# A change to a kernel

A Trainium2 kernel in Tile. Each change is traced through the code before it is run; then its result is given, and at the end why.

## The inputs

From the reference program:

~~~python
D_MODEL = 2048
BATCH = 1
SEQ = 256
DEPTH = 2
HEAD_DIM = 128
N_MIX_HEADS = D_MODEL // HEAD_DIM
N_MIXERS = 4
GROUP_HEADS = N_MIX_HEADS // N_MIXERS
GROUP_W = GROUP_HEADS * HEAD_DIM
MIX_W = N_MIXERS * GROUP_W
BLOCK_Q = 128
ROPE_THETA = 500000.0
FOX_HEADS = GROUP_HEADS
MLA_HEADS = GROUP_HEADS
MLA_Q_RANK = 384
MLA_KV_RANK = 256
MLA_NOPE = 128
MLA_ROPE = 64
MLA_V = 128
SGU_GROUPS = GROUP_HEADS
SGU_CH = HEAD_DIM
SGU_CHUNK = 128
DIFF_HEADS = GROUP_HEADS
DIFF_D = HEAD_DIM // 2
DIFF_ROT = DIFF_D // 4
MEM_LEN = 256
CROSS_HEADS = 4
CROSS_HEAD_DIM = 128
CROSS_W = CROSS_HEADS * CROSS_HEAD_DIM
FFN_HIDDEN = ((8 * D_MODEL // 3 + 255) // 256) * 256
EPS = 1e-6
IN_SIZES = (GROUP_W, GROUP_W, GROUP_W, FOX_HEADS,
            MLA_Q_RANK, MLA_KV_RANK, MLA_ROPE,
            2 * GROUP_W,
            GROUP_W, GROUP_W, GROUP_W)
N_IN = 3 * GROUP_W + FOX_HEADS + MLA_Q_RANK + MLA_KV_RANK + MLA_ROPE + 2 * GROUP_W + 3 * GROUP_W
F32 = jnp.float32
~~~

The reference program's inputs, by name, type and shape:

~~~text
x: float32 [1, 256, 2048]
mem: float32 [1, 256, 2048]
positions: int32 [1, 256]
g_mix: float32 [2, 2048]
w_in: float32 [2, 2048, 4804]
b_f: float32 [2, 4]
g_cq: float32 [2, 384]
g_ckv: float32 [2, 256]
w_uq: float32 [2, 384, 768]
w_ukv: float32 [2, 256, 1024]
sgu_ln_g: float32 [2, 512]
sgu_ln_b: float32 [2, 512]
w_s: float32 [2, 4, 128, 128]
b_s: float32 [2, 4, 128]
lam_q1: float32 [2, 64]
lam_k1: float32 [2, 64]
lam_q2: float32 [2, 64]
lam_k2: float32 [2, 64]
g_diff: float32 [2, 128]
w_o: float32 [2, 2048, 2048]
g_mem: float32 [2048]
g_cross: float32 [2, 2048]
w_cq: float32 [2, 2048, 512]
w_ck: float32 [2, 2048, 512]
w_cv: float32 [2, 2048, 512]
w_co: float32 [2, 512, 2048]
g_ffn: float32 [2, 2048]
w_gate: float32 [2, 2048, 5632]
w_up: float32 [2, 2048, 5632]
w_down: float32 [2, 5632, 2048]
g_final: float32 [2048]
~~~

## The kernel

This version passes the check below. Parts that the changes do not touch are left out, as marked.

~~~python
import math
from collections import deque
from contextlib import ExitStack
import numpy as np
import concourse.bass as bass
import concourse.tile as tile
from concourse import mybir
from concourse.masks import make_identity
F32 = mybir.dt.float32
F32R = mybir.dt.float32r
I32 = mybir.dt.int32
AF = mybir.ActivationFunctionType
ALU = mybir.AluOpType
AX = mybir.AxisListType
PSUM = bass.MemoryType.PSUM
P = 128
T = 2
S = T * P
D = 2048
L = 2
EPS = 1e-6
NC = 4
NEG = -3.0e38
FFN = 5632
NCH = FFN // 512
COLS = dict(
# ... lines 27 to 29 left out
SLOTS = 21
AHEAD = 3
LEAD = 8
O_ORDER = [4, 5, 6, 7, 12, 13, 14, 15, 0, 1, 2, 3, 8, 9, 10, 11]
RAWS = 4
POOLED = ("wco", "wo", "cq", "fk", "fv")
PI_LO = float(np.nextafter(np.float32(np.pi), np.float32(0)))
MAGIC = 1.5 * 2.0 ** 23
def _two_pi_parts():
    def cut(v, bits):
        m, e = math.frexp(v)
        return math.ldexp(math.floor(m * 2 ** bits), e - bits)
    c1 = cut(2 * math.pi, 12)
    c2 = cut(2 * math.pi - c1, 12)
    c3 = float(np.float32(2 * math.pi - c1 - c2))
    return c1, c2, c3
def _freqs():
    f = [500000.0 ** (-i / r) for r in (64, 16) for i in range(0, r, 2)]
    return np.broadcast_to(np.array(f, np.float64).astype(np.float32), (P, 40)).copy()
class Task:
    def __init__(self, gen, deps=()):
        self.gen, self.done, self.deps = gen, False, deps
    def step(self):
        if not self.done:
            try:
                next(self.gen)
            except StopIteration:
                self.done = True
    def drain(self):
        for t in self.deps:
            t.drain()
        while not self.done:
            self.step()
class Until:
    def __init__(self, task, cond):
        self.task, self.cond = task, cond
    def drain(self):
        while not self.cond():
            self.task.step()
class Split:
    def __init__(self, n):
        self.parts, self.tasks, self.lazy = [None] * n, [[] for _ in range(n)], None
        self.late = None
    def prepare(self, k):
        if self.lazy is not None:
            self.lazy[k].drain()
    def need(self, k):
        for t in self.tasks[k // 4]:
            t.drain()
        if self.late is not None and k >= 2:
            self.late.drain()
    def hi(self, k):
        return self.parts[k // 4][0][:, k % 4, :]
    def lo(self, k):
        return self.parts[k // 4][1][:, k % 4, :]
class Group:
    def __init__(self, name, blocks, ncols, xs, turned, done, ks=None, last=False, begin=None, hold=0):
        self.name, self.blocks, self.ncols, self.xs, self.turned, self.done = name, blocks, ncols, xs, turned, done
        self.ks = list(range(sum(k for _, k in blocks))) if ks is None else ks
        self.last, self.begin, self.hold = last, begin, hold
        self.ps = None
class Unit:
    def __init__(self, group, block, k0, n, i):
        self.group, self.block, self.k0, self.n, self.i = group, block, k0, n, i
class Block:
    def __init__(self, src, cols):
        self.src, self.cols, self.raw = src, cols, None
class Kernel:
    def __init__(self, ctx, tc, a, out):
        self.tc, self.nc, self.a, self.out = tc, tc.nc, a, out
        pool = lambda n, b, **k: ctx.enter_context(tc.tile_pool(name=n, bufs=b, **k))
        self.const = pool("const", 1)
        self.xpool = pool("xpool", 1)
        self.raw = pool("raw", RAWS)
        self.whl = pool("whl", 5)
        self.slots = pool("slots", SLOTS)
# ... lines 106 to 111 left out
    def slot(self, name, dtype=F32, shape=(P, 4, 256)):
        return self.slots.tile(list(shape), dtype, tag="slot", name=name)
    def split_tile(self, name):
        return (self.slot(name + "_hi", F32R), self.slot(name + "_lo", F32R))
    def bank(self, name):
        return self.psa.tile([P, 512], F32, tag="att", name=name)
    def tbank(self, name):
        return self.pst.tile([P, 512], F32, tag="tp", name=name)
    def sm(self, name, n, bufs=None):
        return self.small.tile([P, n], F32, tag=f"sm_{name}", name=name, bufs=bufs)
    def soon(self, gen, deps=()):
        t = Task(gen, deps)
        self.urgent.append(t)
        return t
    def later(self, gen):
        def f():
            yield
            yield from gen
        t = Task(f())
        self.background.append(t)
        return t
    @staticmethod
    def wait(*tasks):
        while not all(t.done for t in tasks):
            yield
    def step(self):
        for t in list(self.urgent):
            t.step()
        self.urgent = [t for t in self.urgent if not t.done]
        for t in list(self.background)[:2]:
            t.step()
        self.background = deque(t for t in self.background if not t.done)
    def high(self, src, hi, scale=None):
        if scale is None:
            self.nc.scalar.copy(hi, src)
        else:
            self.nc.scalar.activation(hi, src, AF.Identity, bias=0.0, scale=scale)
    def low(self, src, hi, lo, scale=None, eng=None):
        if scale is None:
            (eng or self.nc.vector).tensor_tensor(out=lo, in0=src, in1=hi.bitcast(F32), op=ALU.subtract)
        else:
            self.nc.vector.scalar_tensor_tensor(out=lo, in0=src, scalar=scale, in1=hi.bitcast(F32), op0=ALU.mult, op1=ALU.subtract)
    def split(self, src, hi, lo, scale=None, eng=None):
        self.high(src, hi, scale)
        self.low(src, hi, lo, scale, eng)
    def split_turned(self, tv, part, j0, gains):
        n = tv.shape[1]
        for i in range(n):
            self.high(tv[:, i, :], part[0][:, j0 + i, :], gains[:, i : i + 1])
        for i in range(n):
            self.low(tv[:, i, :], part[0][:, j0 + i, :], part[1][:, j0 + i, :], gains[:, i : i + 1])
    def drive(self, groups):
        units, held = [], []
        for g in groups:
            i, own = 0, []
            for src, kper in g.blocks:
                b = Block(src, kper * g.ncols)
                step = 1 if not units and not own else 1024 // g.ncols if g.ncols in (256, 512) else 2
                for k0 in range(0, kper, step):
                    n = min(step, kper - k0)
                    own.append(Unit(g, b, k0, n, i))
                    i += n
            if g.hold:
# ... lines 175 to 179 left out
        for i, u in enumerate(units):
            while ready < min(len(units), i + 1 + AHEAD):
                self.convert(units[ready])
                ready += 1
            if u.i == 0 and u.group.begin is not None:
                u.group.begin()
            if u.group.last and u.i >= len(u.group.ks) - LEAD:
                if u.i == len(u.group.ks) - LEAD:
                    for t in range(T):
                        for v in units[i:]:
                            self.multiply_natural(v, [t])
                        u.group.done(u.group.ps, t)
                continue
            if u.group.turned:
# ... lines 194 to 196 left out
            if u.i + u.n == len(u.group.ks):
                u.group.done(u.group.ps)
            self.step()
    def convert(self, u):
        nc, b, nw = self.nc, u.block, u.n * u.group.ncols
        at = self.blocks_.index(b)
        while self.fetched < min(len(self.blocks_), at + RAWS):
            f = self.blocks_[self.fetched]
            f.raw = self.raw.tile([P, 2048], F32, tag="raw", name="raw")
            if self.fetched in self.with_block:
                for i, c in enumerate(range(0, f.cols, nw // u.n)):
                    self.with_block[self.fetched](i)
                    nc.sync.dma_start(f.raw[:, c : c + nw // u.n], f.src[:, c : c + nw // u.n])
            else:
                nc.sync.dma_start(f.raw[:, : f.cols], f.src)
            self.fetched += 1
        for i in range(u.n):
            u.group.xs.prepare(u.group.ks[u.i + i])
        u.hi = self.whl.tile([P, 1024], F32R, tag="whi", name="whi")
        u.lo = self.whl.tile([P, 1024], F32R, tag="wlo", name="wlo")
        self.split(b.raw[:, u.k0 * u.group.ncols : u.k0 * u.group.ncols + nw], u.hi[:, :nw], u.lo[:, :nw], eng=nc.gpsimd if u.group.name in POOLED and u.i % 4 == 0 else None)
    def operands(self, u):
        g = u.group
        if g.ps is None:
            if g.last:
                g.ps = [self.bank(g.name) for _ in range(T)]
            else:
                w = self.psw.tile([P, 2, 512], F32, tag="w", name=g.name)
                g.ps = [w[:, i, :] for i in range(2)]
        for i in range(u.n):
            g.xs.need(g.ks[u.i + i])
            yield u.i + i, g.ks[u.i + i], u.hi[:, i * g.ncols : (i + 1) * g.ncols], u.lo[:, i * g.ncols : (i + 1) * g.ncols]
    def multiply_natural(self, u, ts):
        g, mm = u.group, self.nc.tensor.matmul
        for i, k, wh, wl in self.operands(u):
            for t in ts:
                o = g.ps[t][:, : g.ncols]
                xh, xl = g.xs.hi(k)[:, t * P : (t + 1) * P], g.xs.lo(k)[:, t * P : (t + 1) * P]
                mm(o, xh, wh, start=(i == 0), stop=False)
                mm(o, xh, wl, start=False, stop=False)
                mm(o, xl, wh, start=False, stop=(i == len(g.ks) - 1))
    def multiply_turned(self, u):
        g, mm = u.group, self.nc.tensor.matmul
        nj = g.ncols // P
        for i, k, wh, wl in self.operands(u):
            for j in range(nj):
                o = g.ps[j // 2][:, (j % 2) * S : (j % 2 + 1) * S]
                end = i == len(g.ks) - 1 and (j % 2 == 1 or j == nj - 1)
                h, l = wh[:, j * P : (j + 1) * P], wl[:, j * P : (j + 1) * P]
                mm(o, h, g.xs.hi(k), start=(i == 0 and j % 2 == 0), stop=False)
                mm(o, h, g.xs.lo(k), start=False, stop=False)
                mm(o, l, g.xs.hi(k), start=False, stop=end)
    def blocks(self, name, l, g=None, kper=4):
        ap = self.a[name][l] if g is None else self.a[name][l, g]
        return [(ap[b], kper) for b in range(ap.shape[0])]
    def power(self, dst, src, n):
        self.nc.gpsimd.tensor_tensor(out=dst, in0=src, in1=self.mhalf[:, :n], op=ALU.pow)
    def rms(self, sumsq, n, width, name):
        v = self.sm(name + "v", n)
        self.nc.vector.tensor_scalar(v[:], sumsq, 1.0 / width, EPS, ALU.mult, ALU.add)
        r = self.sm(name, n)
        self.power(r[:], v[:], n)
        return r
    def square_sum(self, src, acc):
        junk = self.work.tile([P, 512], F32, tag="junk", name="junk", bufs=1)
        self.nc.scalar.activation(junk[:, : src.shape[-1]], src, AF.Square, accum_out=acc)
    def new_norm(self, name):
        stats = self.const.tile([P, T * NC], F32, name=name + "st")
        return Split(NC), stats[:].rearrange("p (t c) -> p t c", t=T)
    def norm_chunk(self, st, c, g, name, early):
        nc, xs, stats, xc = self.nc, st[0], st[1], self.x[c]
        part = xs.parts[c] = self.split_tile(name)
        for t in range(T):
            self.square_sum(xc[:, t, :], stats[:, t, c : c + 1])
        st[4] += 1
        yield
        yield
        if early:
            raw = self.slot("xT")
            yield from self.turn_blocks(xc[:], raw)
        for b in range(2):
            tv = raw[:, 2 * b : 2 * b + 2, :] if early else self.turn(xc, 2 * b, 2, "xT")
            self.split_turned(tv, part, 2 * b, self.gains[:, g, 4 * c + 2 * b : 4 * c + 2 * b + 2])
            yield
    def finish_norm(self, stats, name, res):
        ss = self.sm(name + "ss", T)
        self.nc.vector.tensor_reduce(ss[:], stats[:], AX.X, ALU.add)
        res.append(self.rms(ss[:], T, D, name))
        yield
    def spread(self, r, name, rb):
        nc = self.nc
        dg = self.work.tile([P, S], F32, tag="diag", name="diag", bufs=1)
        for t in range(T):
            nc.vector.tensor_scalar(dg[:, t * P : (t + 1) * P], self.ident[:], r[:, t : t + 1], None, ALU.mult)
        yield
        ps = self.bank(name + "ps")
        nc.tensor.matmul(ps[:, :S], self.ones[:], dg[:], start=True, stop=True)
        nc.scalar.copy(rb[:], ps[:, :S])
    @staticmethod
    def twice(ap):
        return ap.unsqueeze(1).to_broadcast([P, 2, S])
# ... lines 298 to 310 left out
    def times(self, r, scale):
        if scale is None:
            return r
        rs = self.sm("rs", T)
        self.nc.vector.tensor_scalar(rs[:], r[:], scale, None, ALU.mult)
        return rs
    def out_natural(self, ps, lo, n, dst, r=None):
        nc = self.nc
        for t in range(T):
            o, i = dst[:, t, :], ps[t][:, lo : lo + n]
            if r is None:
                nc.scalar.copy(o, i)
            else:
                nc.scalar.mul(o, i, r[:, t : t + 1])
    def turn(self, nat, j0, n, name):
        tp = self.tbank(name)
        for j in range(n):
            for t in range(T):
                self.nc.tensor.transpose(tp[:, j * S + t * P : j * S + (t + 1) * P], nat[:, t, (j0 + j) * P : (j0 + j + 1) * P], self.ident[:])
        return tp[:].rearrange("p (j s) -> p j s", j=2)[:, :n, :]
    def turn_blocks(self, nat, dst, n=4):
        src = nat.rearrange("p t (c b i) -> p t c b i", c=4, b=4)
        for i in range(16):
            a, b = i % 4, i // 4
            o = dst[32 * b : 32 * b + 32].rearrange("p c (t a j) -> p t c a j", t=T, a=4)
            self.nc.vector.transpose(o[:, :, :, a, :], src[32 * a : 32 * a + 32, :, :, b, :])
            if i % n == n - 1:
                yield
    def scores(self, pairs, name="s"):
        ps = self.bank(name)
        first = True
        for q, off, nk in ((1, 0, S), (0, S, P)):
            for n, (x, y) in enumerate(pairs):
                if x.dtype == F32R:
                    nk = S
                self.nc.tensor.matmul(ps[:, off : off + nk], x[:, q * P : (q + 1) * P], y[:, :nk], start=first, stop=(q == 0 and n == len(pairs) - 1))
                first = False
        return ps
    def soft(self, ps, name):
        nc = self.nc
        p = self.work.tile([P, 512], F32, tag="p", name=name + "p", bufs=6)
# ... lines 352 to 362 left out
    def inverse(self, sums):
        inv = self.sm("inv", 2, bufs=4)
        self.nc.vector.reciprocal(inv[:], sums[:])
        return inv
    def normalise(self, p, inv):
        for i, (off, nk) in enumerate(((0, S), (S, P))):
            self.nc.vector.tensor_scalar(p[:, off : off + nk], p[:, off : off + nk], inv[:, i : i + 1], None, ALU.mult)
    def turn_p(self, p, name):
        nc = self.nc
        ps = self.tbank(name)
        nc.tensor.transpose(ps[:, 0:P], p[:, S : S + P], self.ident[:])
        nc.tensor.transpose(ps[:, P : 2 * P], p[:, 0:P], self.ident[:])
        nc.tensor.transpose(ps[:, 2 * P : 3 * P], p[:, P : 2 * P], self.ident[:])
        pt = self.work.tile([P, 384], F32, tag="pt", name=name + "t", bufs=3)
        nc.scalar.copy(pt[:], ps[:, :384])
        return pt
    def attend(self, h, pairs, v, y, name):
# ... lines 380 to 388 left out
        o = self.bank(name + "o")
        nc.tensor.matmul(o[:, 0:S], v[:, 0, h * P : (h + 1) * P], pt[:, 0:S], start=True, stop=False)
        nc.tensor.matmul(o[:, P:S], v[:, 1, h * P : (h + 1) * P], pt[:, S : S + P], start=False, stop=True)
        self.split(o[:, :S], y[0][:, h, :], y[1][:, h, :])
    def attend_diff(self, h, l, dq, dk, dv, on, ss):
        nc = self.nc
        maps = [self.bank("d%ds" % (i + 1)) for i in range(2)]
        for q, off, nk in ((1, 0, S), (0, S, P)):
            for i, ps in enumerate(maps):
                r = slice(64 * i, 64 * i + 64)
                nc.tensor.matmul(ps[:, off : off + nk], dq[r, h, q * P : (q + 1) * P], dk[r, h, :nk], start=(q == 1), stop=(q == 0))
        (p1, s1), (p2, s2) = [self.soft(ps, "d%d" % (i + 1)) for i, ps in enumerate(maps)]
        yield
        yield
        self.normalise(p1, self.inverse(s1))
        c2 = self.sm("c2", 2)
        nc.vector.tensor_scalar(c2[:], self.inverse(s2)[:], self.neglam[:, l : l + 1], None, ALU.mult)
        for i, (off, nk) in enumerate(((0, S), (S, P))):
            nc.vector.scalar_tensor_tensor(out=p1[:, off : off + nk], in0=p2[:, off : off + nk], scalar=c2[:, i : i + 1], in1=p1[:, off : off + nk], op0=ALU.mult, op1=ALU.add)
        yield
        yield
        yield
        pt = self.turn_p(p1, "dpt")
        yield
        yield
        o = self.bank("do")
        hs = slice(h * P, (h + 1) * P)
        nc.tensor.matmul(o[:, 0:P], pt[:, 0:P], dv[:, 0, hs], start=True, stop=False)
        nc.tensor.matmul(o[:, P:S], pt[:, P:S], dv[:, 0, hs], start=False, stop=False)
        nc.tensor.matmul(o[:, P:S], pt[:, S : S + P], dv[:, 1, hs], start=False, stop=True)
        nc.vector.tensor_copy(on[:, :, hs], o[:, :S].rearrange("p (t d) -> p t d", t=T))
        yield
        for t in range(T):
            self.square_sum(on[:, t, hs], ss[:, 4 * t + h : 4 * t + h + 1])
    def finish_diff(self, l, heads, on, ss, y):
        nc = self.nc
        for t in heads:
            t.drain()
        lam_init = 0.8 - 0.6 * math.exp(-0.3 * l)
        rd = self.rms(ss[:], 8, P, "drms")
        nc.gpsimd.tensor_scalar(rd[:], rd[:], 1.0 - lam_init, None, ALU.mult)
        for t in range(T):
            ov = on[:, t, :].rearrange("p (h d) -> p h d", h=4)
            nc.gpsimd.tensor_tensor(out=ov, in0=ov, in1=rd[:, 4 * t : 4 * t + 4].unsqueeze(2).to_broadcast([P, 4, P]), op=ALU.mult)
        yield
        yield
        raw = self.slot("ydT")
        yield from self.turn_blocks(on[:], raw)
        for b in range(2):
            self.split(raw[:, 2 * b : 2 * b + 2, :], y[0][:, 2 * b : 2 * b + 2, :], y[1][:, 2 * b : 2 * b + 2, :], self.gsm[:, l, 5:6])
            yield
    def rope(self, x, heads, width, half, cos, sin):
        eng = self.nc.gpsimd
        xv = x.rearrange("p t (h w) -> p t h w", h=heads)
        tmp = self.slot("rope", shape=(P, 4, T, heads, half))
        x1, x2 = xv[:, :, :, 0:half], xv[:, :, :, half : 2 * half]
        c = cos.unsqueeze(2).to_broadcast([P, T, heads, half])
        s = sin.unsqueeze(2).to_broadcast([P, T, heads, half])
        m = [tmp[:, i] for i in range(4)]
        eng.tensor_tensor(out=m[0], in0=x1, in1=c, op=ALU.mult)
        eng.tensor_tensor(out=m[1], in0=x2, in1=s, op=ALU.mult)
        eng.tensor_tensor(out=m[2], in0=x1, in1=s, op=ALU.mult)
        eng.tensor_tensor(out=m[3], in0=x2, in1=c, op=ALU.mult)
        eng.tensor_tensor(out=x1, in0=m[0], in1=m[1], op=ALU.subtract)
        eng.tensor_tensor(out=x2, in0=m[2], in1=m[3], op=ALU.add)
    def constants(self):
        nc, a, c = self.nc, self.a, self.const
        self.gains = c.tile([P, 7, 16], F32, name="gains")
        nc.scalar.dma_start(self.gains[:], a["gains"])
        self.warm = c.tile([P, 1], F32, name="warm")
        self.ones = c.tile([P, P], F32, name="ones")
        nc.vector.memset(self.ones[:], 1.0)
        self.ident = c.tile([P, P], F32, name="ident")
        make_identity(nc, self.ident[:])
        self.mhalf = c.tile([P, 8], F32, name="mhalf")
        nc.vector.memset(self.mhalf[:], -0.5)
        nc.scalar.copy(self.warm[:], self.ones[:, 0:1])
    def constants_mix(self):
        nc, a, c = self.nc, self.a, self.const
        self.gsm = c.tile([P, L, 6], F32, name="gsm")
        nc.gpsimd.dma_start(self.gsm[:], a["gsm"])
        self.bf = c.tile([P, L * 4], F32, name="bf")
        nc.gpsimd.dma_start(self.bf[:], a["bf"].partition_broadcast(P))
        posi = c.tile([P, T], I32, name="posi")
        nc.gpsimd.dma_start(posi[:], a["pos"])
        fr = c.tile([P, 40], F32, name="fr")
        nc.gpsimd.dma_start(fr[:], a["freqs"])
        lq = self.work.tile([1, L, 4, 64], F32, tag="lq", name="lq", bufs=1)
        nc.gpsimd.dma_start(lq[:].rearrange("p l i d -> p (l i d)"), a["lam"])
        self.mask = c.tile([P, S], F32, name="mask")
        nc.gpsimd.memset(self.mask[:], 0.0)
        nc.gpsimd.affine_select(out=self.mask[:, P:], in_=self.mask[:, P:], compare_op=ALU.is_ge, fill=NEG, base=0, pattern=[[-1, P]], channel_multiplier=1)
        self.upper = c.tile([P, 3 * P], F32, name="upper")
        nc.gpsimd.memset(self.upper[:, 0:P], 0.0)
        nc.gpsimd.memset(self.upper[:, P:], 1.0)
        nc.gpsimd.affine_select(out=self.upper[:, P : 2 * P], in_=self.upper[:, P : 2 * P], compare_op=ALU.is_ge, fill=0.0, base=0, pattern=[[1, P]], channel_multiplier=-1)
        for _ in range(8):
            yield
        self.pick = c.tile([P, 6], F32, name="pick")
        for i in range(4):
            nc.vector.tensor_reduce(self.pick[:, i : i + 1], self.ident[:].rearrange("p (h i) -> p h i", h=4)[:, :, i], AX.X, ALU.add)
        for i in range(2):
            nc.vector.tensor_tensor(out=self.pick[:, 4 + i : 5 + i], in0=self.pick[:, 2 * i : 2 * i + 1], in1=self.pick[:, 2 * i + 1 : 2 * i + 2], op=ALU.add)
        dots = c.tile([1, L, 2], F32, name="dots")
        lj = c.tile([1, 64], F32, name="lj")
        for l in range(L):
            for i in range(2):
                nc.vector.tensor_tensor_reduce(out=lj[:], in0=lq[:, l, 2 * i, :], in1=lq[:, l, 2 * i + 1, :], scale=1.0, scalar=0.0, op0=ALU.mult, op1=ALU.add, accum_out=dots[:, l, i : i + 1])
        ex = c.tile([1, L, 2], F32, name="ex")
        nc.scalar.activation(ex[:], dots[:], AF.Exp)
        yield
        nl = c.tile([1, L], F32, name="nl")
        for l in range(L):
            lam_init = 0.8 - 0.6 * math.exp(-0.3 * l)
            nc.vector.scalar_tensor_tensor(out=nl[:, l : l + 1], in0=ex[:, l, 1:2], scalar=lam_init, in1=ex[:, l, 0:1], op0=ALU.subtract, op1=ALU.subtract)
        yield
        yield
        ps = self.bank("lam")
        nc.tensor.matmul(ps[:, :L], self.ones[0:1, :], nl[:], start=True, stop=True)
        self.neglam = c.tile([P, L], F32, name="neglam")
        nc.scalar.copy(self.neglam[:], ps[:, :L])
        pos = c.tile([P, T], F32, name="pos")
        nc.vector.tensor_copy(pos[:], posi[:])
        ang = c.tile([P, T, 40], F32, name="ang")
        for t in range(T):
            nc.vector.tensor_scalar(ang[:, t, :], fr[:], pos[:, t : t + 1], None, ALU.mult)
        kk = c.tile([P, T, 40], F32, name="kk")
        c1, c2, c3 = _two_pi_parts()
        for f in (2.0 ** 20, 2.0 ** 10, 1.0):
            nc.vector.tensor_scalar(kk[:], ang[:], 1.0 / (2 * math.pi * f), MAGIC, ALU.mult, ALU.add)
            nc.vector.tensor_scalar(kk[:], kk[:], MAGIC, None, ALU.subtract)
            for cc in (c1, c2, c3):
                nc.vector.scalar_tensor_tensor(out=ang[:], in0=kk[:], scalar=-cc * f, in1=ang[:], op0=ALU.mult, op1=ALU.add)
            yield
        nc.vector.tensor_scalar(ang[:], ang[:], PI_LO, -PI_LO, ALU.min, ALU.max)
        self.sin = c.tile([P, T, 40], F32, name="sin")
        self.cos = c.tile([P, T, 40], F32, name="cos")
        nc.vector.scalar_tensor_tensor(out=kk[:], in0=ang[:], scalar=-1.0, in1=ang[:], op0=ALU.mult, op1=ALU.min)
# ... lines 527 to 531 left out
    def latent(self, nat, w, nk, off, l, name, xs):
        nc = self.nc
        ss = self.sm(name + "ss", T)
        for t in range(T):
            self.square_sum(nat[:, t, :], ss[:, t : t + 1])
        rc = self.rms(ss[:], T, w, name + "r")
        for _ in range(3):
# ... lines 539 to 549 left out
    def gates(self, z, rows):
        nc = self.nc
        for _ in range(3):
# ... lines 553 to 559 left out
        lf2 = self.work.tile([P, T, 4, 32], F32, tag="lf2", name="lf2", bufs=1)
# ... lines 561 to 573 left out
        for t in range(T):
            nc.tensor.matmul(cp[:, :S], lf2[:, t].rearrange("p h i -> p (h i)"), self.upper[:, P - t * P : 3 * P - t * P], start=(t == 0), stop=(t == 1))
        part = self.slot("cum", F32R, shape=(P, 2, S))
        self.split(cp[:, :S], part[:, 0, :], part[:, 1, :])
# ... lines 578 to 584 left out
    def diff_operand(self, nat, dst, n):
        self.rope(nat, 8, 64, 8, self.cos[:, :, 32:40], self.sin[:, :, 32:40])
        yield
        yield
        yield from self.turn_blocks(nat, dst, n)
    def mla_rotary(self, qr, qrT, kr, krT):
        nc = self.nc
# ... lines 592 to 603 left out
    def gate_weights(self, l, wsT, bs, lnw):
        nc, a = self.nc, self.a
        nc.gpsimd.dma_start(wsT[:], a["w_sT"][l])
        nc.gpsimd.dma_start(bs[:], a["b_s"][l])
        nc.gpsimd.dma_start(lnw[:].rearrange("p i d -> p (i d)"), a["ln"][l].partition_broadcast(P))
        yield
        yield
        nc.gpsimd.affine_select(out=wsT[:], in_=wsT[:], compare_op=ALU.is_ge, fill=0.0, base=0, pattern=[[0, 4], [1, P]], channel_multiplier=-1)
    def gate_norm(self, v, lnw):
        nc = self.nc
        for t in range(T):
# ... lines 615 to 619 left out
            nc.vector.tensor_scalar(ve[:], mv[:, 1:2], EPS, None, ALU.add)
            rs = self.sm("lnr", 1)
            self.power(rs[:], ve[:], 1)
            yield
            nc.vector.tensor_scalar(v[:, t, :], v[:, t, :], mv[:, 0:1], rs[:], ALU.subtract, ALU.mult)
            nc.gpsimd.tensor_tensor(out=v[:, t, :], in0=v[:, t, :], in1=lnw[:, 0, :], op=ALU.mult)
            nc.gpsimd.tensor_tensor(out=v[:, t, :], in0=v[:, t, :], in1=lnw[:, 1, :], op=ALU.add)
            yield
    def gate_mix(self, u, v, wsT, bs, y):
        nc = self.nc
        for t in range(T):
            mx = self.bank("mx")
            for g in range(4):
                hs = slice(g * P, (g + 1) * P)
                nc.tensor.matmul(mx[:, hs], wsT[:, g, :], v[:, t, hs], start=(g == 0), stop=(g == 3))
            for g in range(4):
                hs = slice(g * P, (g + 1) * P)
                nc.vector.scalar_tensor_tensor(out=u[:, t, hs], in0=mx[:, hs], scalar=bs[:, g : g + 1], in1=u[:, t, hs], op0=ALU.add, op1=ALU.mult)
        yield
        raw = self.slot("ysT")
        yield from self.turn_blocks(u[:], raw)
        for b in range(2):
            self.split(raw[:, 2 * b : 2 * b + 2, :], y[0][:, 2 * b : 2 * b + 2, :], y[1][:, 2 * b : 2 * b + 2, :])
            yield
    def mixers(self, l, norm, st, mem):
        y = Split(4)
        s = {}
        hT, rr = norm[0], norm[2]
        cqT, ckvT = Split(1), Split(1)
        def out_dq(ps):
            yield from self.wait(norm[3], self.ready)
            done_turned("dq", 64.0 ** -0.5, self.diff_operand)(ps)
        def done_dq(ps):
            s["dq0"] = self.soon(out_dq(ps), [norm[3], self.ready])
        def done_m1(ps):
            s["dq0"].drain()
            r = rr[0]
            z = self.sm("fz", 8, bufs=1)
            for t in range(T):
                self.nc.vector.scalar_tensor_tensor(out=z[:, 4 * t : 4 * t + 4], in0=ps[t][:, 0:4], scalar=r[:, t : t + 1], in1=self.bf[:, 4 * l : 4 * l + 4], op0=ALU.mult, op1=ALU.add)
            nat = self.slot("cq", shape=(P, T, 384))
            self.out_natural(ps, 4, 384, nat, r)
            cqT.parts[0] = self.split_tile("cqT")
            cqT.tasks[0] = [self.soon(self.latent(nat, 384, 3, 0, l, "cq", cqT))]
            s["rows"] = self.slot("rows", F32R, shape=(P, 2, S))
            s["gates"] = self.soon(self.gates(z, s["rows"]))
        def done_m2(ps):
            r = rr[0]
            krs = self.slot("kr", shape=(P, 2, 2, S))
            s["kr"], s["krT"] = krs[:, 0, :, :P], krs[:, 1, 0, :]
            self.out_natural(ps, 256, 64, s["kr"][:, :, 0:64], r)
            nat = self.slot("ckv", shape=(P, T, 256))
            self.out_natural(ps, 0, 256, nat, r)
            ckvT.parts[0] = self.split_tile("ckvT")
            ckvT.tasks[0] = [self.soon(self.latent(nat, 256, 2, 3, l, "ckv", ckvT))]
        def done_turned(name, scale, turn):
            def f(ps):
                nat = self.slot(name, shape=(P, T, 512))
                self.out_natural(ps, 0, 512, nat, self.times(rr[0], scale))
                s[name] = self.slot(name + "T")
                s["t" + name] = self.soon(turn(nat[:], s[name], 2))
            return f
        def done_latent(name, scale=None):
            def f(ps):
                s[name] = self.slot(name)
                t = s["t" + name] = self.soon(self.out_turned(ps, s[name], None, scale))
                t.drain()
            return f
        def done_uqr(ps):
            s["qr"] = self.slot("qr", shape=(P, T, 256))
            for t in range(T):
                self.nc.scalar.mul(s["qr"][:, t, :], ps[t][:, :256], 192.0 ** -0.5)
            s["qrT"] = self.slot("qrT", shape=(P, 2, S))
            s["rot"] = self.soon(self.mla_rotary(s["qr"], s["qrT"], s["kr"], s["krT"]))
        def done_uv(ps):
            s["lv"] = self.slot("lv", shape=(P, T, 512))
            self.out_natural(ps, 0, 512, s["lv"])
            y.parts[1] = self.split_tile("ym")
            def head(h):
                yield from self.wait(s["rot"], s["tuqn"], s["tukn"])
                yield
                b = (h % 2) * 64
                pairs = [(s["uqn"][:, h, :], s["ukn"][:, h, :]), (s["qrT"][b : b + 64, h // 2, :], s["krT"][b : b + 64, :])]
                yield from self.attend(h, pairs, s["lv"], y.parts[1], "m")
            y.tasks[1] = [self.later(head(h)) for h in range(4)]
        def done_dv(ps):
            dv = self.slot("dv", shape=(P, T, 512))
            self.out_natural(ps, 0, 512, dv, rr[0])
            def all_heads():
                on = self.slot("on", shape=(P, T, 512))
                ss = self.sm("dss", 8, bufs=1)
                yield from self.wait(s["tdq"], s["tdk"])
                heads = [Task(self.attend_diff(h, l, s["dq"], s["dk"], dv, on, ss)) for h in range(4)]
                i = 0
                while not heads[-1].done:
                    for t in heads[: i // 3 + 1]:
                        t.step()
                    i += 1
                    yield
                y.parts[3] = self.split_tile("yd")
                yield from self.finish_diff(l, heads, on, ss, y.parts[3])
            y.tasks[3] = [self.later(all_heads())]
        def done_fv(ps):
            fv = self.slot("fv", shape=(P, T, 512))
            self.out_natural(ps, 0, 512, fv, rr[0])
            y.parts[0] = self.split_tile("yf")
            def head(h):
                yield from self.wait(s["gates"], s["tfq"], s["tfk"])
                yield
                rows = s["rows"][32 * h : 32 * h + 4]
                yield from self.attend(h, [(rows[:, 1, :], rows[:, 0, :]), (s["fq"][:, h, :], s["fk"][:, h, :])], fv, y.parts[0], "f")
            y.tasks[0] = [self.later(head(h)) for h in range(4)]
        def done_v(ps):
            v = s["v"] = self.slot("v", shape=(P, T, 512))
            s["ws"] = self.slot("wsT", shape=(P, 4, P))
            s["bs"] = self.sm("bs", 4, bufs=1)
            lnw = self.slot("lnw", shape=(P, 2, 512))
            s["gw"] = self.soon(self.gate_weights(l, s["ws"], s["bs"], lnw))
            for t in range(T):
                self.nc.scalar.activation(v[:, t, :], ps[t], AF.Gelu_apprx_tanh, bias=0.0, scale=rr[0][:, t : t + 1])
            s["gn"] = self.soon(self.gate_norm(v, lnw))
        def done_u(ps):
            u = self.slot("u", shape=(P, T, 512))
            y.parts[2] = self.split_tile("ys")
            for t in range(T):
                self.nc.scalar.activation(u[:, t, :], ps[t], AF.Gelu_apprx_tanh, bias=0.0, scale=rr[0][:, t : t + 1])
            def mix():
                s["gw"].drain()
                s["gn"].drain()
                yield from self.gate_mix(u, s["v"], s["ws"], s["bs"], y.parts[2])
            y.tasks[2] = [self.soon(mix())]
        def group(name, turned, done):
            return Group(name, self.blocks("w_" + name, l), COLS[name][1] - COLS[name][0], hT, turned, done)
        def up(name, xs, kper, ncols, turned, done):
            return Group(name, self.blocks("w_" + name, l, kper=kper), ncols, xs, turned, done)
        yield group("dq", False, done_dq)
        yield group("m1", False, done_m1)
# ... lines 757 to 767 left out
        yield group("u", False, done_u)
        for c in range(NC):
            yield Group("wo", self.blocks("w_o", l, c), 512, y, False, self.into_x(c, st, 1 + 3 * l, "cT", c < NC - 1), O_ORDER, begin=mem if c == NC - 1 else None, hold=0 if c else 4)
    def into_x(self, c, st=None, g=None, name=None, early=False):
        def f(ps):
            for t in range(T):
                x = self.x[c][:, t, :]
                self.nc.vector.tensor_tensor(out=x, in0=ps[t][:], in1=x, op=ALU.add)
            if st is not None:
                st[0].tasks[c] = [self.soon(self.norm_chunk(st, c, g, name, early))]
                if c == NC - 1:
                    self.norm_after(st)
        return f
    def norm_after(self, st):
        chunks = [t for c in st[0].tasks for t in c]
        def f():
            while st[4] < NC:
                yield
            yield
            yield from self.finish_norm(st[1], "rn", st[2])
        st[3] = self.soon(f(), chunks)
    def norm(self, name):
        xs, stats = self.new_norm(name)
        return [xs, stats, [], None, 0]
    def take(self, m, xs, k, g):
        part, j = xs.parts[k // 4], k % 4
        self.split(m[:, j, :], part[0][:, j, :], part[1][:, j, :], self.gains[:, g, k : k + 1])
    def squares(self, m, c, acc):
        nc = self.nc
        nc.scalar.square(m[:], m[:])
        yield
        add = lambda o, a, b: nc.gpsimd.tensor_tensor(out=o, in0=a, in1=b, op=ALU.add)
        add(m[:, 0:2, :], m[:, 0:2, :], m[:, 2:4, :])
        add(acc[:] if c == 0 else m[:, 0, :], m[:, 0, :], m[:, 1, :])
        if c:
            add(acc[:], acc[:], m[:, 0, :])
    def from_squares(self, acc, res, r):
        ps = self.bank("ss")
        for t in range(T):
            self.nc.tensor.matmul(ps[:, t : t + 1], acc[:, t * P : (t + 1) * P], self.ones[:, 0:1], start=(t == 0), stop=(t == T - 1))
        v = self.sm("ssv", T)
        self.nc.vector.tensor_scalar(v[:], ps[:, 0:T], 1.0 / D, EPS, ALU.mult, ALU.add)
        self.power(r[:], v[:], T)
        res.append(r)
        yield
    def memory(self, xs, acc):
        def fetch(c):
            m = self.slot("memT")
            self.nc.gpsimd.dma_start(m[:].rearrange("p j s -> p (j s)"), self.a["memT"][c])
            return m
        xs.taken = 0
        m = fetch(0)
        yield
        for c in range(NC):
            nxt = fetch(c + 1) if c + 1 < NC else None
            xs.parts[c] = self.split_tile("memTs")
            for j in range(4):
# ... lines 825 to 827 left out
            xs.taken += 1
            if acc is not None:
                yield from self.squares(m, c, acc)
            m = nxt
            yield
    def memory_rms(self, acc, taken, res):
        while not taken.done:
            yield
        yield
        yield from self.from_squares(acc, res, self.const.tile([P, T], F32, name="memr"))
        rb = self.const.tile([P, S], F32, name="memrb")
        yield from self.spread(res[0], "memr", rb)
        res.append(rb)
    def start_memory(self, l, memT, mres):
        def f():
            acc = self.const.tile([P, S], F32, name="macc") if l == 0 else None
            t = self.soon(self.memory(memT, acc))
            for c in range(NC):
                memT.tasks[c] = [Until(t, lambda c=c: memT.taken > c)]
            if l == 0:
                memT.rms = self.soon(self.memory_rms(acc, t, mres), [t])
        return f
    def attend_memory(self, before, q, kT, h, p_out):
        nc = self.nc
        yield from self.wait(*before)
        if h < 2:
            yield
        ps = self.bank("cs")
        for t in range(T):
            nc.tensor.matmul(ps[:, t * S : (t + 1) * S], q[:, h, t * P : (t + 1) * P], kT[:, h, :], start=(t == 0), stop=(t == 1))
        nm = self.sm("nm", 2, bufs=4)
        nc.vector.tensor_reduce(nm[:], ps[:].rearrange("p (t k) -> p t k", t=T), AX.X, ALU.max, negate=True)
        p = self.work.tile([P, 512], F32, tag="p", name="cp", bufs=6)
# ... lines 861 to 867 left out
        yield
        tp = self.tbank("cpt")
        for kt in range(2):
            for t in range(T):
                nc.tensor.transpose(tp[:, kt * S + t * P : kt * S + (t + 1) * P], p[:, t * S + kt * P : t * S + (kt + 1) * P], self.ident[:])
        nc.scalar.copy(p_out, tp[:])
    def cross(self, l, norm, st, memT, mres):
        s = {}
        y, cT = Split(1), norm[0]
        def out_q(ps):
            nat = self.slot("cq", shape=(P, T, 512))
            self.out_natural(ps, 0, 512, nat, self.times(norm[2][0], 128.0 ** -0.5))
            s["q"] = self.slot("cqT")
            yield
            yield from self.turn_blocks(nat[:], s["q"])
        def done_q(ps):
            norm[3].drain()
            s["tq"] = self.soon(out_q(ps))
        def done_k(ps):
            if l == 0:
                memT.rms.drain()
            kT = self.slot("ckT")
            s["tk"] = self.soon(self.out_turned(ps, kT, mres[1]))
            s["p"] = [self.slot("cpT", shape=(P, 2, 512)) for _ in range(2)]
            s["heads"] = [self.later(self.attend_memory((s["tq"], s["tk"]), s["q"], kT, h, s["p"][h // 2][:, h % 2, :])) for h in range(4)]
        def out_v(ps, hh):
# ... lines 894 to 902 left out
            for i in range(2):
                h = 2 * hh + i
                for kt in range(2):
                    self.nc.tensor.matmul(o[:, i * S : (i + 1) * S], v[:, kt, h * P : (h + 1) * P], s["p"][hh][:, i, kt * S : (kt + 1) * S], start=(i == 0 and kt == 0), stop=(i == 1 and kt == 1))
            ov = o[:].rearrange("p (i s) -> p i s", i=2)
            self.split(ov, y.parts[0][0][:, 2 * hh : 2 * hh + 2, :], y.parts[0][1][:, 2 * hh : 2 * hh + 2, :])
        def done_v(hh):
            def f(ps):
                s["tv%d" % hh] = self.soon(out_v(ps, hh))
                if hh == 1:
                    y.tasks[0] = [s["tv0"]]
                    y.late = s["tv1"]
            return f
        yield Group("cq", self.blocks("w_cq", l), 512, cT, False, done_q)
        yield Group("ck", self.blocks("w_ck", l), 512, memT, True, done_k)
        for hh in range(2):
            yield Group("cv", self.blocks("w_cv", l, hh, 8), 256, memT, False, done_v(hh))
        for c in range(NC):
            yield Group("wco", self.blocks("w_co", l, c), 512, y, False, self.into_x(c, st, 2 + 3 * l, "fT"), hold=0 if c else 1)
    def ffn(self, l, norm, st):
        nc, a, fT = self.nc, self.a, norm[0]
        s = {}
        def done_gate(ps):
            norm[3].drain()
            r = norm[2][0]
            s["g"] = self.slot("silu", shape=(P, T, 512))
            for t in range(T):
                nc.scalar.activation(s["g"][:, t, :], ps[t], AF.Silu, bias=0.0, scale=r[:, t : t + 1])
        def out_up(ps, g, part):
            r = norm[2][0]
            for t in range(T):
                nc.vector.scalar_tensor_tensor(out=g[:, t, :], in0=ps[t], scalar=r[:, t : t + 1], in1=g[:, t, :], op0=ALU.mult, op1=ALU.mult)
            yield
            raw = self.slot("hidT")
            yield from self.turn_blocks(g, raw)
            for b in range(2):
                self.split(raw[:, 2 * b : 2 * b + 2, :], part[0][:, 2 * b : 2 * b + 2, :], part[1][:, 2 * b : 2 * b + 2, :])
                yield
        def done_up(hid, j):
            def f(ps):
                hid.parts[j] = self.split_tile("hid")
                hid.tasks[j] = [self.soon(out_up(ps, s["g"], hid.parts[j]))]
            return f
        for j0, j1 in ((0, 6), (6, NCH)):
            hid = Split(j1 - j0)
            for j in range(j0, j1):
                yield Group("gate", self.blocks("w_gate", l, j), 512, fT, False, done_gate)
                yield Group("up", self.blocks("w_up", l, j), 512, fT, False, done_up(hid, j - j0))
            for c in range(NC):
                w = [(a["w_down"][l, c, b], 4) for b in range(j0, j1)]
                if j1 < NCH:
                    done = self.into_x(c)
                elif l + 1 < L:
                    done = self.into_x(c, st, 3 * (l + 1), "hT", c < NC - 1)
                else:
                    done = self.final(c, st[1])
                yield Group("down", w, 512, hid, False, done, last=(l == L - 1 and j1 == NCH and c == NC - 1))
    def final(self, c, stats):
        nc = self.nc
        def add(ps, t):
            x = self.x[c][:, t, :]
            nc.vector.tensor_tensor(out=x, in0=ps[t][:], in1=x, op=ALU.add)
            self.square_sum(x, stats[:, t, c : c + 1])
            return x, self.gf[c // 2][:, (c % 2) * 512 : (c % 2 + 1) * 512]
        def whole(ps):
            if c == 0:
                self.gf = [self.slot("gf", shape=(P, 1024)) for _ in range(2)]
                for i in range(2):
                    nc.gpsimd.dma_start(self.gf[i][:], self.a["g_final"][:, i * 1024 : (i + 1) * 1024].partition_broadcast(P))
            for t in range(T):
                x, g = add(ps, t)
                nc.gpsimd.tensor_tensor(out=x, in0=x, in1=g, op=ALU.mult)
        def finish(ps, t):
            xc, g = add(ps, t)
            ss = self.sm("rfinss", 1)
            nc.vector.tensor_reduce(ss[:], stats[:, t, :], AX.X, ALU.add)
            r = self.rms(ss[:], 1, D, "rfin")
            for i in (0, 1, 2, 3):
                x = self.x[i][:, t, :]
                if i == 1 or (i == 0 and t == 0):
                    nc.scalar.mul(x, x, r[:])
                elif i == 2 and t == 0:
                    nc.gpsimd.tensor_scalar(x, x, r[:], None, ALU.mult)
                elif i == 3:
                    nc.vector.scalar_tensor_tensor(out=x, in0=x, scalar=r[:], in1=g, op0=ALU.mult, op1=ALU.mult)
                else:
                    nc.vector.tensor_scalar(x, x, r[:], None, ALU.mult)
                nc.sync.dma_start(self.out[t * P : (t + 1) * P, i * 512 : (i + 1) * 512], x)
        return finish if c == NC - 1 else whole
    def run(self):
        nc, a = self.nc, self.a
        self.constants()
        self.x = [self.xpool.tile([P, T, 512], F32, name=f"x{c}") for c in range(NC)]
        norm = self.norm("n0")
        hT, res = norm[0], norm[2]
        acc = self.const.tile([P, S], F32, name="xacc")
        xT = [self.slot("xT") for _ in range(NC)]
        def fetch(c):
            def f(i):
                nc.sync.dma_start(xT[c][:, i, :], a["xT"][c, :, i * S : (i + 1) * S])
            return f
        def first(k):
            if k % 4 == 0:
                hT.parts[k // 4] = self.split_tile("hT")
            self.take(xT[k // 4], hT, k, 0)
            yield
        def setup():
            for c in range(NC):
                while not hT.lazy[4 * c + 3].done:
                    yield
                yield from self.squares(xT[c], c, acc)
                nc.sync.dma_start(self.x[c][:], a["x"][:, c * 512 : (c + 1) * 512].rearrange("(t p) d -> p t d", p=P))
            yield
            yield
            yield
            yield from self.from_squares(acc, res, self.const.tile([P, T], F32, name="xr"))
        self.with_block = {c: fetch(c) for c in range(NC)}
        hT.lazy = [Task(first(k)) for k in range(4 * NC)]
        norm[3] = self.soon(setup(), hT.lazy)
        self.ready = self.soon(self.constants_mix())
        groups, mres = [], []
        for l in range(L):
            after = self.norm("n1")
            memT = Split(NC)
            groups += self.mixers(l, norm, after, self.start_memory(l, memT, mres))
            norm, after = after, self.norm("n2")
            groups += self.cross(l, norm, after, memT, mres)
            norm, after = after, self.norm("n0")
            groups += self.ffn(l, norm, after)
            norm = after
        self.drive(groups)
def _pack(w, kper=4):
    lead, (k, n) = w.shape[:-2], w.shape[-2:]
    w = w.reshape(lead + (k // (P * kper), kper, P, n))
    w = np.swapaxes(w, -3, -2)
    return np.ascontiguousarray(w.reshape(lead + (k // (P * kper), P, kper * n)))
def _groups(w, width=512):
    l, k, n = w.shape
    return w.reshape(l, k, n // width, width).transpose(0, 2, 1, 3)
def _ktiles(w, order):
    l, g, k, n = w.shape
    return w.reshape(l, g, k // P, P, n)[:, :, order].reshape(l, g, k, n)
def _layout(i):
    f = {k: np.asarray(v) for k, v in i.items()}
    a = {}
    for name, (lo, hi) in COLS.items():
        a["w_" + name] = _pack(f["w_in"][:, :, lo:hi])
    uq = f["w_uq"].reshape(L, 384, 4, 192)
    a["w_uqn"] = _pack(uq[..., :128].reshape(L, 384, 512), 3)
    a["w_uqr"] = _pack(uq[..., 128:].reshape(L, 384, 256), 3)
    uk = f["w_ukv"].reshape(L, 256, 4, 256)
    a["w_ukn"] = _pack(uk[..., :128].reshape(L, 256, 512), 2)
    a["w_uv"] = _pack(uk[..., 128:].reshape(L, 256, 512), 2)
    a["w_o"] = _pack(_ktiles(_groups(f["w_o"]), O_ORDER))
    a["w_cq"] = _pack(f["w_cq"])
    a["w_ck"] = _pack(f["w_ck"])
    a["w_cv"] = _pack(_groups(f["w_cv"], 256), 8)
    a["w_co"] = _pack(_groups(f["w_co"]))
    a["w_gate"] = _pack(_groups(f["w_gate"]))
    a["w_up"] = _pack(_groups(f["w_up"]))
    a["w_down"] = _pack(_groups(f["w_down"]))
    a["x"] = f["x"].reshape(S, D)
    for name, key in (("xT", "x"), ("memT", "mem")):
        a[name] = f[key].reshape(S, NC, 4, P).transpose(1, 3, 2, 0).reshape(NC, P, 4 * S)
    a["pos"] = np.ascontiguousarray(f["positions"].reshape(T, P).T)
    a["freqs"] = _freqs()
    g = np.stack([f["g_mix"][0], f["g_cross"][0], f["g_ffn"][0], f["g_mix"][1], f["g_cross"][1], f["g_ffn"][1], f["g_mem"]])
    a["gains"] = np.ascontiguousarray(g.reshape(7, 16, P).transpose(2, 0, 1))
    gs = np.concatenate([f["g_cq"].reshape(L, 3, P), f["g_ckv"].reshape(L, 2, P), f["g_diff"].reshape(L, 1, P)], 1)
    a["gsm"] = np.ascontiguousarray(gs.transpose(2, 0, 1))
    a["bf"] = f["b_f"].reshape(1, L * 4)
    a["lam"] = np.ascontiguousarray(np.stack([f["lam_q1"], f["lam_k1"], f["lam_q2"], f["lam_k2"]], 1).reshape(1, L * 256))
    a["w_sT"] = np.ascontiguousarray(f["w_s"].transpose(0, 3, 1, 2))
    a["b_s"] = np.ascontiguousarray(f["b_s"].transpose(0, 2, 1))
    a["ln"] = np.ascontiguousarray(np.stack([f["sgu_ln_g"], f["sgu_ln_b"]], 1).reshape(L, 1, 1024))
    a["g_final"] = f["g_final"].reshape(1, D)
    return {k: np.ascontiguousarray(v) for k, v in a.items()}
def _build(arrays):
    import concourse.bacc as bacc
    nc = bacc.Bacc("TRN2", target_bir_lowering=False, num_devices=1)
    aps = {n: nc.dram_tensor(f"in_{n}", v.shape, mybir.dt.from_np(v.dtype), kind="ExternalInput").ap() for n, v in arrays.items()}
    out = nc.dram_tensor("out_0", (S, D), F32, kind="ExternalOutput").ap()
    with tile.TileContext(nc) as tc:
        with ExitStack() as ctx:
            ctx.enter_context(tc.manual_schedule())
            Kernel(ctx, tc, aps, out).run()
    return nc
def kernel(**inputs):
    from concourse.bass_utils import run_bass_kernel_spmd
    arrays = _layout(inputs)
    nc = _build(arrays)
    r = run_bass_kernel_spmd(nc, [{f"in_{n}": v for n, v in arrays.items()}], core_ids=[0])
    return r.results[0]["out_0"].reshape(1, S, D)
~~~

## The check

Each version is built for the chip and then run in the instruction-level simulator with its race detector on. The run must end, and the outputs must be finite and agree with the reference within bounds. A version can fail by a data race, a semaphore race, a deadlock, NaN or inf, wrong values, a read of memory that it has not written, or a refusal by the build. The simulator fills memory that was never written with NaN and refuses most reads of bytes that still belong to an earlier tile. Tile gives a tile its slot at its first write; tiles of one tag take their slots in the order in which the code first writes them, while other ready work may be reordered; a deadlock over slots is found when the kernel is built. The race detector takes semaphore waits and drains, with what follows from them, as order. Queue order serves between TensorE's matmuls and transposes, except in the row-tile case below; on another engine it does not order a compute instruction's write after an earlier compute instruction's read, whatever the distance. It also counts as data races, when nothing orders them, two engines on one PSUM bank and 32-partition quadrant, reads included; two matmuls from different row tiles of one tiling mode into one bank and quadrant; and two Pool instructions in which different Q7 cores both read or both write the same 16 partitions, the cores being counted from each operand's start partition. A wait on an engine's compute instruction covers its earlier compute instructions. Most reads of SBUF or PSUM bytes last written under another tensor's name are refused, padding included.

## Change 1, to the kernel above

~~~diff
--- before.py
+++ after.py
@@ -451,8 +451,9 @@
         eng.tensor_tensor(out=m[3], in0=x2, in1=c, op=ALU.mult)
         eng.tensor_tensor(out=x1, in0=m[0], in1=m[1], op=ALU.subtract)
         eng.tensor_tensor(out=x2, in0=m[2], in1=m[3], op=ALU.add)
-    def constants(self):
+    def constants(self, first):
         nc, a, c = self.nc, self.a, self.const
+        nc.scalar.dma_start(first, a["xT"][0, :, 0:S])
         self.gains = c.tile([P, 7, 16], F32, name="gains")
         nc.scalar.dma_start(self.gains[:], a["gains"])
         self.warm = c.tile([P, 1], F32, name="warm")
@@ -463,6 +464,9 @@
         self.mhalf = c.tile([P, 8], F32, name="mhalf")
         nc.vector.memset(self.mhalf[:], -0.5)
         nc.scalar.copy(self.warm[:], self.ones[:, 0:1])
+        idle = self.tbank("idle")
+        for i in range(7):
+            nc.tensor.matmul(idle[:, :P], self.ones[:], self.ones[:], start=(i == 0), stop=(i == 6))
     def constants_mix(self):
         nc, a, c = self.nc, self.a, self.const
         self.gsm = c.tile([P, L, 6], F32, name="gsm")
@@ -991,15 +995,15 @@
         return finish if c == NC - 1 else whole
     def run(self):
         nc, a = self.nc, self.a
-        self.constants()
+        xT = [self.slot("xT") for _ in range(NC)]
+        self.constants(xT[0][:, 0, :])
         self.x = [self.xpool.tile([P, T, 512], F32, name=f"x{c}") for c in range(NC)]
-        norm = self.norm("n0")
+        norm = self.norm("nx")
         hT, res = norm[0], norm[2]
-        acc = self.const.tile([P, S], F32, name="xacc")
-        xT = [self.slot("xT") for _ in range(NC)]
         def fetch(c):
             def f(i):
-                nc.sync.dma_start(xT[c][:, i, :], a["xT"][c, :, i * S : (i + 1) * S])
+                if c or i:
+                    nc.sync.dma_start(xT[c][:, i, :], a["xT"][c, :, i * S : (i + 1) * S])
             return f
         def first(k):
             if k % 4 == 0:
@@ -1007,15 +1011,21 @@
             self.take(xT[k // 4], hT, k, 0)
             yield
         def setup():
+            while not hT.lazy[-1].done:
+                yield
             for c in range(NC):
-                while not hT.lazy[4 * c + 3].done:
-                    yield
-                yield from self.squares(xT[c], c, acc)
                 nc.sync.dma_start(self.x[c][:], a["x"][:, c * 512 : (c + 1) * 512].rearrange("(t p) d -> p t d", p=P))
-            yield
-            yield
-            yield
-            yield from self.from_squares(acc, res, self.const.tile([P, T], F32, name="xr"))
+            for _ in range(3):
+                yield
+            for c in range(NC):
+                for t in range(T):
+                    self.square_sum(self.x[c][:, t, :], norm[1][:, t, c : c + 1])
+                yield
+            rs = []
+            yield from self.finish_norm(norm[1], "rn", rs)
+            r = self.const.tile([P, T], F32, name="xr")
+            nc.vector.tensor_copy(r[:], rs[0][:])
+            res.append(r)
         self.with_block = {c: fetch(c) for c in range(NC)}
         hT.lazy = [Task(first(k)) for k in range(4 * NC)]
         norm[3] = self.soon(setup(), hT.lazy)
~~~

### Trace

1. The diff in order.
 - `constants(self, first)` gains a parameter and a scalar-queue DMA of `a["xT"][0, :, 0:S]` into `first`, 256 fp32 per partition.
 - Seven matmuls of `self.ones` by itself go into a new `tbank("idle")`, tag `tp`, columns 0..127.
 - `xT` (four tiles of tag `slot`) is made before `constants`.
 - The first norm is named `"nx"` instead of `"n0"`, so its stats tile is `nxst`. The tile `xacc` is gone.
 - `fetch` skips its DMA for c = 0, i = 0.
 - `setup` waits for `hT.lazy[-1]`, loads `self.x`, sums squares into `norm[1]`, runs `finish_norm(norm[1], "rn", rs)` and copies the result to `xr`.

2. The moved DMA. Source `a["xT"]` has shape (4, 128, 1024), so `[0, :, 0:256]` is [128, 256], which matches `xT[0][:, 0, :]`. `convert` walks `range(0, 2048, 512)` for block 0, so i = 0..3. Pieces 1, 2 and 3 still come from `nc.sync`, and `if c or i` drops only (0, 0). `take(xT[0], hT, 0, 0)` reads `m[:, 0, :]`, whose bytes are now written by the scalar DMA under the same tile. Tile tracks that read after write, so it is covered. For c = 1..3 all four pieces are fetched.

3. The slots. `xT[0]` is first written by that DMA, and the other three by `fetch(1..3)` in block order. `squares` no longer overwrites `xT`, so `take` is the last accessor of those tiles and they free no later than before.

4. The idle matmuls. `self.ones` is memset by VectorE earlier in `constants`, and both operands are fp32 [128, 128] in SBUF. The output is 512 bytes per partition, inside one 2 KiB bank. The start flag is on i = 0 and the stop flag on i = 6. Is an unread bank a hazard? The next `tp` tile is written by TensorE transposes, in order on the same engine, and `turn` and `turn_p` read back only columns that they wrote. The Trainium skill's PSUM page says that a first matmul clears bits over its bank, and no other group is open in this one. These matmuls are harmless.

5. Readiness of `res`. `done_dq` makes `out_dq` wait on `norm[3]` and `self.ready`; `done_m1` runs `s["dq0"].drain()`, which drains `norm[3]`, whose deps are all of `hT.lazy`. `while not hT.lazy[-1].done` therefore ends. The Python side cannot spin for ever here.

6. The arithmetic of the new sums. `square_sum(self.x[c][:, t, :], ...)` is an ACT Square over 512 columns with `accum_out` into one column. `tensor_reduce` over the four c columns gives [P, 2], and `rms` divides by D and takes the power -0.5. This gives, per row, the same quantity that the old transposed sum gave. `r` in `const` holds it beyond any reuse of the small tag `sm_rn`. `self.x` is changed only by `into_x`, much later.

7. Which tile is `norm[1]`? `setup` is a nested generator that reads the name `norm` from `run`. The call `self.soon(setup(), hT.lazy)` only builds a `Task` and appends it; the body starts at the first `next`, from `Kernel.step` or `drain`, and both first happen inside `self.drive(groups)`. Before `drive`, the loop over l rebinds `norm`:
 - l = 0: `norm` becomes n1, then n2, then `self.norm("n0")`, call its stats tile A (`n0st`).
 - l = 1: n1, n2, then a second `self.norm("n0")`, call its stats tile B (`n0st`), and `norm = after`.

 So when `setup` runs, `norm[1]` is B, not `nxst`. The old body used `hT`, `res` and `acc`, none of which is rebound, so it was not exposed to this. `res.append(r)` still reaches the right list.

8. Does that only misplace data? `setup` writes all eight columns of B and `finish_norm` reads the same B, so the first rms would be right. In the last FFN, `final(c, st[1])` has st = the l = 1 `after`, again B. It rewrites columns c = 0..3 for each t before `finish` reduces `stats[:, t, :]`. Values alone would survive.

9. What of the slot? `new_norm` allocates `self.const.tile([P, T * NC], F32, name=name + "st")` from `pool("const", 1)`, without a tag. Is the tag taken from the name? The four `xpool` tiles, made in one list comprehension in a pool of one buffer and alive together for the whole kernel, work only if their names `x0`..`x3` separate them. So A and B, both named `n0st`, share one slot.
 - Before the change: the first `n0` tile was never written. A is written by `norm_chunk` at the end of layer 0's FFN and last read by `finish_norm`; B is first written in `final`. Lifetimes A then B fit one slot.
 - After: B is first written during the first groups, by `square_sum` in `setup`. Its last access is the `tensor_reduce` in `finish`, the last part of the kernel.
 - A's first write, `square_sum(xc[:, t, :], stats[:, t, c : c + 1])` from `into_x(c, st, 3 * (l + 1), "hT", ...)` with l = 0, needs that slot while B holds it.

10. Can B be released before A's write? Its release depends on all its accessors, and these include `final`'s accumulations and reduce. Those depend on layer 1's x, which depends on layer 1's `rr[0]`, computed by `finish_norm` from A. The chain is: A's write waits for B's release, B's release waits for `final`, and `final` waits for A. That is a cycle. Had the tag come from the variable name `stats` instead, all stats tiles would share one slot and B would block even n1, with the same end.

11. The remaining places. The tile `nxst` is never written, so it takes no slot. The junk tile (`bufs=1`) is only written by ACT and released in turn. The omitted lines of `drive` and `constants_mix` do not bear on steps 7 to 10, since the rebinding of `norm` and the `n0st` allocation are printed.

12. Weighing. The data path, the idle matmuls and the arithmetic hold. The late-bound `norm` makes `setup` use the final norm's stats tile, which keeps the only `n0st` slot from the start to the end while layer 0's `n0st` tile must be written in between. This holds on every schedule, and it should show as a deadlock over slots when the kernel is built. The residual doubt is how the builder keys untagged tiles of equal name.

Verdict before the run: it deadlocks (chance of passing: 6 in 100).

### Result

The version deadlocked.

~~~text
DeadlockException: Deadlock detected!
Tile raw_8626 (needed by I-8627, InstDMACopy from kernel.py::211) is waiting for a slot of tag 'raw' (without tag= or offset=, a tile's tag is its name) of pool 'raw' (bufs=4); all of that tag's slots are held by raw_8473, raw_8513, raw_8549, raw_8583.
Tile n0st_120 (needed by I-8606, InstActivation from kernel.py::262) is waiting for a slot of tag 'n0st' (without tag= or offset=, a tile's tag is its name) of pool 'const' (bufs=1); all of that tag's slots are held by n0st_123.
If the tiles on a line above must be live at the same time, raise bufs= for their tag or give some of them another tag.
  line 1103, in kernel: nc = _build(arrays)
  line 1095, in _build: with tile.TileContext(nc) as tc:
~~~

## Trying a fix

Steps 7 to 10 found this: n0st_120 is their tile A, needed by I-8606 at line 262, and n0st_123, which holds the slot, is their B. The raw_8626 line is likely a consequence. The repair must bind the first norm's stats before the layer loop rebinds norm.

~~~diff
--- before.py
+++ after.py
@@ -1000,5 +1000,5 @@
         self.x = [self.xpool.tile([P, T, 512], F32, name=f"x{c}") for c in range(NC)]
         norm = self.norm("nx")
-        hT, res = norm[0], norm[2]
+        hT, stats, res = norm[:3]
         def fetch(c):
             def f(i):
@@ -1020,8 +1020,8 @@
             for c in range(NC):
                 for t in range(T):
-                    self.square_sum(self.x[c][:, t, :], norm[1][:, t, c : c + 1])
+                    self.square_sum(self.x[c][:, t, :], stats[:, t, c : c + 1])
                 yield
             rs = []
-            yield from self.finish_norm(norm[1], "rn", rs)
+            yield from self.finish_norm(stats, "rn", rs)
             r = self.const.tile([P, T], F32, name="xr")
             nc.vector.tensor_copy(r[:], rs[0][:])
~~~

The name stats is not rebound in run, so setup writes and reduces nxst, and the last norm's n0st is first written in final, after layer 0's tile has served. The extra tile takes 32 bytes of data per partition, before padding, while xacc with 1024 bytes is gone. A second fault could hide in the unread idle bank or in left-out lines, but the printed order gives no cycle and no unwritten read, so passing is likely. Chance of passing: 91 in 100.

The patched version passed the check.

The run confirms that with `stats` bound before the loop the slots no longer form a cycle, and that the rest of the change passes with it; the patched version was not run on a chip. The patch cures the fault. It gives up no part of the change and adds no waits beyond those of the tile `setup` was meant to use. The idle matmuls and the moved DMA passed only together with the rest.

## Why change 1 failed

A generator reads a name of its enclosing function when its body runs, not when it is created. Tiles of equal name in one pool, without `tag=` or `offset=`, share that tag's slots, and the pool `const` has one buffer, so one slot.

In the older kernel `setup` used `acc`, which is not rebound, and the tiles named `n0st` were written at the end of layer 0 and again in `final`, one after the other.

On a chip. The build stops while the instructions are being ordered, so no program exists and nothing reaches a chip.

The trace in hindsight. Steps 7, 9 and 10 decided it, and they hold. The failing run settles the doubt left in step 12, how untagged tiles are keyed: the message says by name, as step 9 inferred from the `xpool` tiles. The aside at the end of step 10, on a tag taken from the variable name `stats`, is a sound conditional whose premise the message rules out. One statement in step 6 is false, without effect on the verdict: `self.x` is not changed only by `into_x`, since `final` writes it as well, later still. Step 11 set aside the left-out lines of `drive` and `constants_mix`; the verdict did not rest on them. The `raw` tiles in the message were not foreseen; they no longer block in the patched version, which fits a backlog behind the cycle. No second fault was named, and none showed in the run of the patched version.

To carry over. When a change makes a generator or closure read a name of the enclosing function, check whether that name is rebound before the body first runs. If it is, check which tile it really reaches: whether the values are still right, and whether that tile holds a slot of its tag (without `tag=` or `offset=`, a tile's tag is its name) that another tile of the tag must have before the first can be released.
